# A change to a kernel

A Trainium2 kernel in raw Bass. Each change is traced through the code before it is run; then its result is given, and at the end why.

## The inputs

From the reference program:

~~~python
D_MODEL = 1024
BATCH = 1
SEQ = 512
DEPTH = 1
CHUNK = 64
MIX_WIDTH = D_MODEL
ATTN_WIDTH = MIX_WIDTH // 2
N_HEADS = 8
HEAD_DIM = ATTN_WIDTH // N_HEADS
POOL_WIDTH = MIX_WIDTH - ATTN_WIDTH
POOL_WINDOWS = (2, 4, 8, 16)
N_POOL_GROUPS = len(POOL_WINDOWS)
POOL_GROUP = POOL_WIDTH // N_POOL_GROUPS
IN_WIDTH = 3 * ATTN_WIDTH + N_HEADS + POOL_WIDTH
D_FF = -(-(8 * D_MODEL) // (3 * 256)) * 256
Q_BLOCK = 128
EPS = 1e-6
DEPTH_2 = 2
ROPE_THETA = 500000.0
NORM_EPS = 1e-6
N_MIXERS = 2
DA_HEADS = 8
DA_HEAD_DIM = D_MODEL // (2 * DA_HEADS)
DA_ROT = DA_HEAD_DIM // 4
MLA_HEADS = 16
MLA_Q_RANK = 384
MLA_KV_RANK = 256
MLA_NOPE = 64
MLA_ROPE = 32
MLA_V = 64
FFN_HIDDEN = 2816
CONV_WIDTH = 3
N_DA_LAYERS = (DEPTH_2 + N_MIXERS - 1) // N_MIXERS
N_MLA_LAYERS = DEPTH_2 // N_MIXERS
_drawn_inputs = setup_inputs
def setup_inputs(seed=0):
    out = dict(first_inputs(seed))
    for name, value in second_inputs(seed + 1).items():
        if name != "x":
            out[name + "_2"] = value
    return out
def setup_inputs(seed=0):
    import zlib
    import numpy as np
    out = dict(_drawn_inputs(seed))
    spreads = {}
    factors = {'attn_norm_g_2': 4.182,
     'ffn_norm_g_2': 6.633,
     'da_lam_q1_2': 8.0,
     'da_subln_g_2': 7.915,
     'mla_q_norm_g_2': 21.463,
     'mla_kv_norm_g_2': 23.728,
     'ffn_conv_b_2': 6.418,
     'final_norm_g_2': 32.286}
    for name, (base, spread) in spreads.items():
        noise = np.random.default_rng([zlib.crc32(name.encode()), seed]).standard_normal(out[name].shape)
        drawn = base * np.exp(spread * noise) if base else spread * noise
        out[name] = __import__('jax').numpy.asarray(drawn.astype(out[name].dtype))
    for name, factor in factors.items():
        out[name] = (out[name] * factor).astype(out[name].dtype)
    return out
~~~

## The kernel

This version passes the check below. Parts that the changes do not touch are left out, as marked.

~~~python
from contextlib import ExitStack
import concourse.bass as bass
from concourse import mybir
P = 128
S = 512
D = 1024
SLOT = 1024
FW = 528
EPS = 1e-6
PARTS = (range(0, 4), range(4, 8), range(8, 11))
BIG = float(2.0 ** 100)
F32 = mybir.dt.float32
# ... lines 13 to 16 left out
C_ID, C_MA, C_MC, C_ONE = 0, 128, 256, 384
# ... lines 18 to 23 left out
V_N1, V_N2, V_FG, V_AN, V_FN, V_PS, V_QN, V_KN, V_SL, V_CV = 0, 8, 16, 24, 40, 56, 60, 63, 65, 66
V_END = 66 + 352
LN_EXP = "natural_log_exp_and_others"
NT, NFS, NB, NRAW, NSP = 34, 9, 8, 2, 3
STN = 8
WAIT = "wait"
SIGNALS = {
# ... lines 31 to 37 stand in the diff
    "diag": {"dve": 1}, "over": {"pe": 1}, "over_copy": {"act": 1},
    "tok_qk": {"act": 1}, "tok_q": {"act": 1}, "tok_k": {"act": 1}, "tok_lat": {"act": 1}, "tok_f": {"act": 1},
    "rope": {"pool": 3}, "heads": {"pe": 1},
    "key_row": {"act": 1}, "score": {"pe": 1}, "max": {"dve": 1}, "exp": {"act": 1},
    "p_one": {"dve": 2}, "p_two": {"dve": 4}, "turn": {"pe": 1}, "value": {"pe": 1},
    "o_sq": {"act": 1}, "o_copy": {"act": 1}, "o_scale": {"dve": 1},
    "gate_in": {"dve": 2}, "gate_exp": {"act": 2}, "gate_log": {"dve": 1}, "gate_sum": {"pe": 1},
    "gate_base": {"dve": 1}, "gate_rows": {}, "gate_cq": {"act": 1},
    "scaled": {"dve": 1}, "silu": {"act": 1}, "tap2": {"act": 1}, "tap1": {"dve": 1}, "tap0": {"dve": 1},
    "prod": {"dve": 1}, "u_zero": {"pool": 1}, "window": {"pool": 1}, "ramp": {"pool": 1}, "less": {"dve": 1},
    "fg_cols": {"dve": 1}, "settle": {"dve": 1}, "lam_in": {"dve": 1}, "lam_exp": {"act": 1}, "lam": {"dve": 3},
# ... lines 49 to 53 left out
        self.kind = kind
        for name, value in fields.items():
            object.__setattr__(self, name, value)
class Group:
    done = turned = False
# ... lines 59 to 62 left out
        self.i, self.free, self.ready = i, [], []
class Ring:
    def __init__(self, n):
        self.fr = [Slot(i) for i in range(n)]
    def get(self):
        s = self.fr.pop(0)
        s.ready = []
        return s
    def put(self, s, *done):
        s.free = list(done)
        self.fr.append(s)
class Engine:
    def __init__(self, e):
        self.e, self.past = e, {}
    def wait_ge(self, sem, count):
        if self.past.get(id(sem), 0) < count:
            self.past[id(sem)] = count
            self.e.wait_ge(sem, count)
def counts(items):
    out = []
    for x in items:
        if isinstance(x, list):
            out += counts(x)
        elif x is not None:
            out.append(x)
    return out
LAG = {"pe": 100.0, "act": 40.0, "dve": 40.0, "pool": 120.0}
HIDDEN = {"pe": 0.0, "act": 85.0, "dve": 80.0, "pool": 0.0}
PATIENCE = {"pe": 100.0, "act": 60.0, "dve": 60.0, "pool": 0.0}
def width_of(ap):
    n = 1
    for x in ap.shape[1:]:
        n *= x
    return n
def takes(kind, eng, f):
    def mm(n):
        return max(110.0, n / 2.19)
    def act(n, cols=0):
        return 170.0 + 93.0 * cols + 0.83 * n
    def dve(n):
        return 150.0 + 1.04 * n
# ... lines 104 to 109 stand in the diff
            return 3 * mm(512)
        if kind == "score":
            return (3 if f["gate"] is None else 4) * mm((f["i"] + 1) * P) + 62
        if kind == "value":
            return 3 * sum(mm(n * P) for n in range(1, 5))
        if kind == "turn":
            return 110.0 * (f["i"] + 1)
        if kind == "sums":
            return 450.0 * len(f["xs"])
        return {"gate_sum": 2500.0, "vec": 150.0}.get(kind, 440.0)
    if eng == "act":
        if kind in ("hi", "square"):
            return act(width_of(f["src"]), 0 if isinstance(f["scale"], float) else 1)
        if kind == "exp":
# ... lines 124 to 143 stand in the diff
        return 5000.0 if width_of(f["v1"]) == 256 else 2100.0
    return {"acc": 1595.0, "window": 1250.0, "kpe_copy": 1130.0, "k_zero": 520.0, "ramp": 220.0}.get(kind, 120.0)
def build(nc, a, out):
    with ExitStack() as ctx:
        def sb(name, shape, dt):
            return ctx.enter_context(nc.sbuf_tensor(name, shape, dt))
        def sem(name):
            return ctx.enter_context(nc.semaphore(name))
        XT = sb("XT", [P, 8, S], F32)
        RAW = sb("RAW", [P, NRAW, SLOT], F32)
        WH = sb("WH", [P, NSP, SLOT], F32R)
        WL = sb("WL", [P, NSP, SLOT], F32R)
        CN = sb("CN", [P, C_END], F32)
        RC = sb("RC", [P, 384], F32R)
        VEC = sb("VEC", [P, V_END], F32)
        TOK = sb("TOK", [P, 4, 672], F32)
        FS = sb("FS", [P, NFS, FW], F32)
        R = sb("R", [P, NT, S], F32R)
        KT = sb("KT", [P, 16, S], F32R)
        PT = sb("PT", [P, 2, 20 * P], F32R)
        SM = sb("SM", [P, 640], F32)
        BK = [ctx.enter_context(nc.psum_tensor(f"bk{i}", [P, S], F32)) for i in range(NB)]
        on = {f"{kind}_{eng}": sem(f"{kind}_{eng}") for kind, engs in SIGNALS.items() for eng in engs}
        s_raw = [sem(f"s_raw{i}") for i in range(NRAW)]
        s_x = [sem(f"s_x{i}") for i in range(4)]
        s_id, s_n1, s_cv, s_cn, s_st, s_tri, s_lm, s_c, s_fin = (sem(n) for n in (
            "s_id", "s_n1", "s_cv", "s_cn", "s_st", "s_tri", "s_lm", "s_c", "s_fin"))
        s_out = [sem(f"s_out{i}") for i in range(8)]
        IDN, ONES = CN[:, C_ID:C_ID + P], CN[:, C_ONE:C_ONE + P]
        IDR, MASK_C, MASK_H = RC[:, 0:P], RC[:, P:2 * P], RC[:, 2 * P:3 * P]
        def col(c):
            return VEC[:, c:c + 1]
        steps, made, newest = [], {}, {}
# ... lines 177 to 184 left out
        strands, ready_at, free_at = [], {}, dict.fromkeys(LAG, 0.0)
# ... lines 186 to 204 left out
        def step(kind, **fields):
            return kind, fields
# ... lines 207 to 214 left out
        serial, hot = [0], []
        def spawn(gen, rank=1):
            serial[0] += 1
            strands.append(Strand(gen, (rank, serial[0])))
            return strands[-1]
# ... lines 220 to 248 left out
        tiles, fsl, banks = Ring(NT), Ring(NFS), Ring(NB)
        taken = {"gemm": 0, "one": 0}
        cap = {"gemm": NB, "one": 4, "kept": 0}
        def bank(use="one"):
            while not banks.fr or taken[use] >= cap[use]:
                yield None
            taken[use] += 1
            b = banks.get()
            b.use = use
            return b
        def put_bank(b, *done):
            taken[b.use] -= 1
            banks.put(b, *done)
# ... lines 262 to 271 left out
        def fill(pair, n=0):
            while len(tiles.fr) < 2 + n:
                yield None
            pair.h, pair.l = tiles.get(), tiles.get()
            return pair
        queue = []
        def ticket():
            t = Group()
            queue.append(t)
            return t
        def fill_by(t, pairs):
            while queue[0] is not t:
                yield None
            for p in pairs:
                yield from fill(p, cap["kept"])
            queue.pop(0)
# ... lines 288 to 300 stand in the diff
        def chunk(nk, width, *pieces):
            chunks.append((nk, width, pieces))
        def wap(w, r0, nk, c0, cw):
            return w[r0:r0 + nk * P, c0:c0 + cw].rearrange("(t p) c -> p t c", p=P)
        w_in, w_out = a["w_in"][0], a["w_out"][0]
        w_gate, w_up, w_down = a["w_gate"][0], a["w_up"][0], a["w_down"][0]
# ... lines 307 to 315 stand in the diff
                    chunk(n, 264, (0, wap(w, k * P, n, vo + g * 256, 256)), (256, wap(w, k * P, n, extra, 8)))
            else:
                for k in (0, 4):
                    chunk(4, 256, (0, wap(w, k * P, 4, vo + g * 256, 256)))
        def plan_rows(w, r0, nk):
            for c in (0, 512):
                for k in range(0, nk, 2):
                    chunk(2, 512, (0, wap(w, r0 + k * P, 2, c, 512)))
        def plan_last_rows(w, r0):
            for k in (0, 1):
                chunk(1, 1024, (0, wap(w, r0 + k * P, 1, 0, 1024)))
        def plan_ffn(part, pieces, down):
            for fb in PARTS[part]:
                for k in range(0, 8, 2):
# ... lines 330 to 336 stand in the diff
        plan_rows(w_out, 0, 2)
        chunk(4, 128, (0, a["w_pool"][0].rearrange("g c d -> c g d")))
        plan_rows(w_out, 512, 4)
        plan_last_rows(w_out, 256)
        for part in range(len(PARTS)):
            plan_ffn(part, ((w_gate, 0), (w_up, 0)), w_down)
        for g in range(4):
            plan_qk(qkv, g, 0, 1024)
# ... lines 345 to 352 left out
        for k in range(0, 8, 2):
            chunk(2, 512, (0, wap(m_in, k * P, 2, 0, 512)))
        for k in (0, 4):
            chunk(4, 160, (0, wap(m_in, k * P, 4, 512, 160)))
        for g in range(4):
            chunk(2, 384, (0, wap(uq, 0, 2, g * 384, 384)))
            chunk(1, 384, (0, wap(uq, 256, 1, g * 384, 384)))
            if g == 2:
                plan_rows(m_o, 0, 2)
            chunk(2, 512, (0, wap(ukv, 0, 2, g * 512, 512)))
# ... lines 363 to 367 left out
        landed, lands, w_split, w_low, w_used = [], {}, {}, {}, {}
        raw_cnt = [0] * NRAW
        for n, (nk, width, pieces) in enumerate(chunks):
            raw_cnt[n % NRAW] += 16 * len(pieces)
            landed.append(raw_cnt[n % NRAW])
        at, wires = [0], [0.0]
        def coming(n, t):
            nk, width, _ = chunks[n]
            wires[0] = max(wires[0], t) + nk * width * P * 4 / 190.0
            ready_at[id(s_raw[n % NRAW]), landed[n]] = wires[0] + 2500.0
        def high_weights(which):
            for n in which:
# ... lines 380 to 392 stand in the diff
                    coming(n + NRAW, at_time(lo.dve))
        def weights():
            n = at[0]
            at[0] += 1
            while n not in w_low:
                yield None
            return n, chunks[n][0], w_low[n].dve
        def newest_use():
            return w_used[at[0] - 1]
        def gemm_f(X, nk_total, nm, evict, m0=0):
            bk, k = [None] * nm, 0
            while k < nk_total:
                n, nk, split = yield from weights()
                xs = [X[k + j] for j in range(nk)]
                while any(x.ready is None for x in xs):
                    yield None
                for m in range(nm):
                    if bk[m] is None:
                        bk[m] = yield from bank("gemm")
                    st = yield step("gemm_f", n=n, m=m, bank=bk[m].i, xs=[(x.h.i, x.l.i) for x in xs], start=k == 0,
                                    stop=k + nk == nk_total, after=counts([split, *[x.ready for x in xs], *(bk[m].free if k == 0 else [])]))
# ... lines 414 to 418 left out
        def gemm_t(X, nk_total, width, evict):
            bk, k = [None] * 4, 0
            while k < nk_total:
                n, nk, split = yield from weights()
# ... lines 423 to 425 left out
                for t in range(4):
                    if bk[t] is None:
                        bk[t] = yield from bank("gemm")
                    st = yield step("gemm_t", n=n, t=t, bank=bk[t].i, width=width, xs=[(x.h.i, x.l.i) for x in xs], start=k == 0,
                                    stop=k + nk == nk_total, after=counts([split, *[x.ready for x in xs], *(bk[t].free if k == 0 else [])]))
                    if t == 3:
                        w_used[n] = st.pe
                    if k + nk == nk_total:
                        spawn(evict(t, bk[t], st.pe))
                k += nk
        def root(x, n, inv_d, after):
            v, l, y, c, o = (small(n) for _ in range(5))
            st = yield step("root_in", x=x, v=v, inv_d=inv_d, after=counts(after))
# ... lines 439 to 441 left out
        class Norm:
            rooted = spread = b = None
            shut, uses, squared = False, 0, None
            def __init__(self, g=0, split=True, cols=None, sq_cols=None, bc=True, inv_d=1.0 / D, scaled=False):
                self.inv_d, self.bcast, self.scaled = inv_d, bc, scaled
                self.cols, self.sq_cols, self.g, self.split = cols, sq_cols, g, split
                self.sums = [None, None]
# ... lines 449 to 456 stand in the diff
                    spawn(self.square(f, 1), 2)
# ... lines 458 to 464 stand in the diff
                sq = yield step("square", dst=FS[:, s.i, 0:S], src=XT[:, f, :], scale=sc, after=counts([x_done[f], s.free]))
                self.squared = sq.act
                if self.sums[which] is None:
                    self.sums[which] = (s, sq.act)
                else:
# ... lines 470 to 473 left out
                    st = yield step("acc", acc=FS[:, acc.i, 0:S], x=FS[:, s.i, 0:S], after=counts([before, sq.act]))
                    self.sums[which] = (acc, st.pool)
                    fsl.put(s, st.pool)
                self.whole[which] += 1
            def total(self):
                r = self
                n = 2 if r.sq_cols is not None else 1
# ... lines 481 to 484 left out
                st = yield step("sums", bank=bk.i, xs=[FS[:, s.i, 0:S] for s, _ in accs],
# ... lines 486 to 528 left out
        x_done = [[] for _ in range(8)]
# ... lines 530 to 542 left out
        def last_residual(O, nxt):
            ws, add = [], add_x(nxt)
            for ms in (range(6), range(6, 8)):
                bk = {}
                for k in (0, 1):
                    if len(ws) == k:
                        ws.append((yield from weights()))
                    n, _, split = ws[k]
                    while O[k].ready is None:
                        yield None
                    for m in ms:
                        if k == 0:
                            bk[m] = yield from bank("gemm")
                        st = yield step("gemm_f", n=n, m=m, bank=bk[m].i, xs=[(O[k].h.i, O[k].l.i)], start=k == 0, stop=k == 1,
                                        after=counts([split, O[k].ready, *(bk[m].free if k == 0 else [])]))
                        if k == 1:
                            spawn(add(m, bk[m], st.pe))
                    if m == 7:
                        w_used[n] = st.pe
            for pair in O:
                drop(pair, newest_use())
        def landing(s, t):
            ready_at[id(s), 16] = t
            return (s, 16)
# ... lines 567 to 606 stand in the diff
            put_bank(b, st.act)
            flags.vec = True
        def constants():
            while any(x.ready is None for x in N.X):
                yield None
            yield from vectors(V_N2, 66)
            fsl.put(stg[0], newest["act"])
            yield step("consts", after=[(s_cn, 16)])
            flags.consts = True
            b = yield from bank()
            st = yield step("cvec", bank=b.i, src=FS[0:88, stg[1].i, 0:4 * P], after=counts(b.free))
# ... lines 618 to 630 stand in the diff
        def turn_heads(c0, width, n, after, ups, put):
            b = yield from bank()
            st = yield step("heads", bank=b.i, c0=c0 + n * width, width=width, after=counts([b.free, after]))
            ups.append(st.pe)
            done = yield from put(n, BK[b.i], st.pe)
            put_bank(b, *done)
        def q_tiles(rows, Q):
            def put(n, bank, done):
                lo = yield from split_pair(Q[n], bank[0:rows, :], [done], rows=slice(0, rows))
                return [lo]
            return put
        def k_tiles(base):
            def put(n, bank, done):
                parts, his = [(base + (2 * n + x) * 2, slice(64 * x, 64 * x + 64)) for x in (0, 1)], []
                for i, r in parts:
# ... lines 646 to 652 stand in the diff
        def k_tiles64(base):
            def put(n, bank, done):
                i = base + 2 * n
                while i not in lat.k:
                    yield None
                lo = yield from halves(KT[0:64, i, :], KT[0:64, i + 1, :], bank[0:64, :], [done], None, kfree[i] + kfree[i + 1])
                kready[i] = [lo, lat.k[i]]
                return [lo]
            return put
        def attention(groups, kind, lag):
# ... lines 663 to 667 left out
            state.scored = state.turned = state.headed = 0
            state.halves = {}
            def key_rows(G, h, u):
                while u > state.scored + 2 or not (flags.consts and G.gated) or not tiles.fr:
                    yield None
                ck = tiles.get()
                st = yield step("key_row", dst=R[:, ck.i, :], src=G.ck, head=G.h0 + h, after=counts([ck.free, G.ck_done]))
# ... lines 675 to 741 left out
            def values(n):
# ... lines 743 to 747 left out
                pair = G.O[h if kind == "da" else h // 2]
# ... lines 749 to 762 left out
                O = BK[b.i]
# ... lines 764 to 782 left out
                else:
                    rows = slice(64 * odd, 64 * odd + 64)
# ... lines 785 to 825 left out
        def qkv_group(G, g, N, kind, spent, prior=None, before=None, between=None):
# ... lines 827 to 889 left out
        def gates():
# ... lines 891 to 908 left out
            cut = yield from split_pair(c, BK[b.i][0:8, :], [st.pe], rows=slice(0, 8))
# ... lines 910 to 966 left out
        def mix():
            n, nk, split = yield from weights()
# ... lines 969 to 1040 left out
        def settle(N):
# ... lines 1042 to 1047 left out
        def lam_sums():
            s = yield from fslot()
            emit("lam_load", i=s.i, after=counts(s.free))
            ready_at[id(s_lm), 64] = free_at["dve"] + 4000.0
            ls, subg = small(4), small(1)
            st = yield step("lam_in", i=s.i, ls=ls, after=[(s_lm, 64)])
            fsl.put(s, st.dve)
            st = yield step("lam_exp", ls=ls, after=[st.dve])
            st = yield step("lam", ls=ls, subg=subg, after=[st.act])
            for G in Gs:
                G.nlam, G.subg = ls[:, 3:4], subg
# ... lines 1059 to 1119 left out
        def mla_group(G, g, prior, before):
# ... lines 1121 to 1164 left out
            spawn(turn_in())
            for n in range(4):
                spawn(turn_k(n))
                spawn(turn_q(n))
# ... lines 1169 to 1173 left out
            if g == 3:
                for pair in CX:
                    drop(pair, newest_use())
        fgg = small(8)
        def products():
            cap["gemm"], cap["kept"] = 5, 3
            spawn(gates(), 0)
            yield from qkv_group(A0, 0, N, "fg", False)
            attention([A0, A1], "fg", 2)
            yield from qkv_group(A1, 1, N, "fg", False, A0)
# ... lines 1184 to 1189 stand in the diff
            yield from residual(MX, 4)
            N2 = Norm(g=V_N2)
            spawn(gates_over())
            cap["gemm"] = 6
            yield from last_residual(A1.O, N2)
            st = yield step("fg_cols", dst=fgg, after=[])
            cap["gemm"], cap["kept"] = NB, 0
            last = Group()
            def da_norm():
                last.n = Norm(cols=fgg, sq_cols=VEC[:, V_FG:V_FG + 8])
                return last.n
# ... lines 1201 to 1207 stand in the diff
                prior, before = (Gs[g - 1] if g else A1), (Gs[g - 2] if g > 1 else None)
                yield from qkv_group(Gs[g], g, ND, "da", g == 3, prior, before, first_part() if g == 2 else None)
            for g in (1, 2):
                yield from till(Gs[g])
                yield from residual(Gs[g].O, 2)
            N3 = Norm(g=V_FN)
            cap["gemm"] = 6
            yield from last_residual(Gs[3].O, N3)
            cap["gemm"] = NB
# ... lines 1217 to 1221 left out
            cap["gemm"] = 5
            for f in range(5):
                spawn(turn_lat(f), 0)
            spawn(latents(), 0)
            spawn(kpe(), 0)
            yield from gemm_t(NM.X, 8, 512, ev_lat(NM, 0, 512))
            yield from gemm_t(NM.X, 8, 160, ev_lat(NM, 512, 160))
# ... lines 1229 to 1255 left out
        def one_out(NL, t, c, g):
            b = yield from bank()
            st = yield step("out_turn", t=t, c=c, bank=b.i, after=counts([b.free, *x_done[4 * c:4 * c + 4]]))
            o = yield from fslot()
            st = yield step("out_scale", dst=FS[:, o.i, 0:S], bank=b.i, r=NL.r[:, t:t + 1], g=FS[:, g.i, 0:S],
                            after=counts([st.pe, o.free, NL.rooted]))
            put_bank(b, st.dve)
            emit("out_store", t=t, c=c, src=FS[:, o.i, 0:S], after=[st.dve])
            fsl.put(o, (s_out[2 * t + c], 16))
        spawn(products(), 3)
        run()
        assert at[0] == len(chunks)
        def sync_program(e):
            w = Engine(e)
            def load(n):
                nk, width, pieces = chunks[n]
                dst = RAW[:, n % NRAW, 0:nk * width].rearrange("p (t c) -> p t c", c=width)
                for o, src in pieces:
                    e.dma_start(dst[:, :, o:o + src.shape[2]], src).then_inc(s_raw[n % NRAW], 16)
            x = a["x"][0]
            xq = x.rearrange("(t p) c -> p t c", p=P)
# ... lines 1277 to 1284 stand in the diff
            for name in ("norm1_g", "norm2_g", "final_g", "attn_norm_g_2", "ffn_norm_g_2", "pool_scale", "mla_q_norm_g_2",
                         "mla_kv_norm_g_2", "da_subln_g_2"):
                v = a[name].rearrange("(t p) -> t p", p=P) if name == "final_g" else a[name].rearrange("l (t p) -> (l t) p", p=P)
                if r0:
                    e.dma_start(FS[r0:r0 + v.shape[0], stg[0].i, 0:P], v).then_inc(s_st, 16)
                r0 += v.shape[0]
# ... lines 1291 to 1297 left out
            for st in steps:
                if st.kind == "load":
                    w.wait_ge(*st.of.dve)
                    load(st.n)
# ... lines 1302 to 1307 left out
                elif st.kind == "gate_rows":
                    for done in st.after:
                        w.wait_ge(*done)
                    for r0, src, dst in st.rows:
                        e.dma_start(FS[r0:29 + r0:4, dst, 0:S], R[0:8, src, :].bitcast(F32)).then_inc(s_c, 16)
# ... lines 1313 to 1317 left out
                elif st.kind == "fin_load":
                    for done in st.after:
                        w.wait_ge(*done)
                    for c in (0, 1):
                        src = a["final_norm_g_2"][512 * c:512 * c + 512].partition_broadcast(P)
                        e.dma_start(FS[:, st.at[c], 0:S], src).then_inc(s_fin, 16)
# ... lines 1324 to 1330 left out
        def tensor_program(e):
# ... lines 1332 to 1339 left out
            for st in steps:
                k = st.kind
                if k == "gemm_f":
                    for done in st.after:
                        w.wait_ge(*done)
                    nk, width, _ = chunks[st.n]
                    m, top = st.m * P, len(st.xs) - 1
                    wh, wl = (x[:, st.n % NSP, 0:nk * width].rearrange("p (t c) -> p t c", c=width) for x in (WH, WL))
                    for j, (xh, xl) in enumerate(st.xs):
                        mm = three(BK[st.bank][:, :], wh[:, j, m:m + P], wl[:, j, m:m + P], R[:, xh, :], R[:, xl, :],
                                   st.start and j == 0, st.stop and j == top)
                    mm.then_inc(on["gemm_f_pe"], 1)
                elif k == "gemm_t":
                    for done in st.after:
                        w.wait_ge(*done)
                    nk, width, _ = chunks[st.n]
                    t, top = slice(st.t * P, st.t * P + P), len(st.xs) - 1
                    wh, wl = (x[:, st.n % NSP, 0:nk * width].rearrange("p (t c) -> p t c", c=width) for x in (WH, WL))
                    dst = BK[st.bank][:, 0:st.width]
                    for j, (xh, xl) in enumerate(st.xs):
                        e.matmul(dst, R[:, xh, t], wh[:, j, :], start=st.start and j == 0, stop=False)
                        e.matmul(dst, R[:, xl, t], wh[:, j, :], start=False, stop=False)
                        mm = e.matmul(dst, R[:, xh, t], wl[:, j, :], start=False, stop=st.stop and j == top)
                    mm.then_inc(on["gemm_t_pe"], 1)
                elif k == "mix":
                    for done in st.after:
# ... lines 1366 to 1371 stand in the diff
                    for t in range(4):
                        mm = turn(BK[st.bank][:, t * P:t * P + P], st.src[t])
                    mm.then_inc(on["x_turn_pe"], 1)
                elif k == "vec":
                    for done in st.after:
                        w.wait_ge(*done)
                    turn(BK[st.bank][:, 0:st.hi], st.src, CN[0:st.hi, C_ID:C_ID + st.hi]).then_inc(on["vec_pe"], 1)
                elif k == "cvec":
# ... lines 1380 to 1382 left out
                    for n in range(4):
                        mm = turn(BK[st.bank][:, 88 * n:88 * n + 88], st.src[:, n * P:n * P + P], CN[0:88, C_ID:C_ID + 88])
                    mm.then_inc(on["cvec_pe"], 1)
# ... lines 1386 to 1388 left out
                elif k == "sums":
                    for done in st.after:
                        w.wait_ge(*done)
                    for n, x in enumerate(st.xs):
                        for t in range(4):
                            mm = e.matmul(BK[st.bank][:, 4 * n + t:4 * n + t + 1], x[:, t * P:t * P + P], ONES[:, 0:1],
                                          start=True, stop=True)
                    mm.then_inc(on["sums_pe"], 1)
                elif k == "over":
                    for done in st.after:
                        w.wait_ge(*done)
                    for t in range(4):
                        mm = e.matmul(BK[st.bank][:, t * P:t * P + P], ONES, st.src[:, t * P:t * P + P], start=True, stop=True)
                    mm.then_inc(on["over_pe"], 1)
                elif k == "heads":
                    for done in st.after:
                        w.wait_ge(*done)
                    for t in range(4):
                        mm = turn(BK[st.bank][0:st.width, t * P:t * P + P], TOK[:, t, st.c0:st.c0 + st.width])
                    mm.then_inc(on["heads_pe"], 1)
# ... lines 1409 to 1421 left out
                elif k == "turn":
                    for done in st.after:
                        w.wait_ge(*done)
                    for j in range(st.i + 1):
                        o = (st.i - j if st.odd else j) * P
                        mm = turn(BK[st.bank][:, o:o + P], st.src[:, j * P:j * P + P])
                    mm.then_inc(on["turn_pe"], 1)
                elif k == "value":
                    for done in st.after:
                        w.wait_ge(*done)
                    for j, (vh, vl, o) in enumerate(st.vs):
                        g0, n = (5 * (3 - j) if st.odd else 6 * j + 1) * P, (4 - j) * P
                        mm = three(BK[st.bank][:, j * P:S], R[:, vh, o:o + P], R[:, vl, o:o + P], PT[:, 0, g0:g0 + n],
                                   PT[:, 1, g0:g0 + n], j == 0, j == 3)
                    mm.then_inc(on["value_pe"], 1)
                elif k == "gate_sum":
# ... lines 1438 to 1440 left out
                    for n in range(4):
                        mm = e.matmul(BK[st.bank][0:8, n * P:S], st.lf[:, 8 * n:8 * n + 8], st.tri[:, 0:S - n * P],
                                      start=n == 0, stop=n == 3)
                    mm.then_inc(on["gate_sum_pe"], 1)
                elif k == "out_turn":
                    for done in st.after:
                        w.wait_ge(*done)
                    for f in range(4):
                        mm = turn(BK[st.bank][:, f * P:f * P + P], XT[:, 4 * st.c + f, st.t * P:st.t * P + P])
                    mm.then_inc(on["out_turn_pe"], 1)
        def vector_program(e):
# ... lines 1452 to 1454 left out
            for st in steps:
# ... lines 1456 to 1462 left out
                elif k == "lo":
                    for done in st.after:
                        w.wait_ge(*done)
                    high = st.high.bitcast(F32)
                    if st.scale is None:
                        e.tensor_tensor(st.dst, st.src, high, ALU.subtract).then_inc(on["lo_dve"], 1)
                    else:
                        times_add(st.dst, st.src, st.scale, high, ALU.mult, ALU.subtract).then_inc(on["lo_dve"], 1)
                elif k == "add":
                    for done in st.after:
                        w.wait_ge(*done)
                    e.tensor_tensor(XT[:, st.m, :], BK[st.bank][:, :], XT[:, st.m, :], ALU.add).then_inc(on["add_dve"], 1)
                elif k == "x_copy_v":
                    for done in st.after:
                        w.wait_ge(*done)
                    e.tensor_copy(XT[:, st.f, :], BK[st.bank][:, :]).then_inc(on["x_copy_v_dve"], 1)
# ... lines 1479 to 1483 left out
                elif k == "root_in":
                    for done in st.after:
                        w.wait_ge(*done)
                    e.tensor_scalar(st.v, st.x, st.inv_d, EPS, ALU.mult, ALU.add).then_inc(on["root_in_dve"], 1)
                elif k == "root_out":
# ... lines 1489 to 1494 left out
                    e.tensor_scalar(st.c, st.c, -0.5, 1.5, ALU.mult, ALU.add).then_inc(on["root_out_dve"], 1)
# ... lines 1496 to 1519 left out
                elif k == "max":
                    for done in st.after:
                        w.wait_ge(*done)
                    e.tensor_reduce(st.dst, st.src, AX.X, ALU.max, negate=True).then_inc(on["max_dve"], 1)
# ... lines 1524 to 1529 left out
                elif k == "p_two":
# ... lines 1531 to 1538 left out
                    times_add(st.p1, st.p1, st.rz[:, 0:1], st.p2, ALU.mult, ALU.add).then_inc(on["p_two_dve"], 1)
# ... lines 1540 to 1543 left out
                elif k == "gate_in":
# ... lines 1545 to 1548 left out
                    e.tensor_tensor(z3, f3, st.bf.unsqueeze(1).to_broadcast([P, 4, 8]), ALU.add).then_inc(on["gate_in_dve"], 1)
# ... lines 1550 to 1555 left out
                elif k == "gate_base":
                    for done in st.after:
                        w.wait_ge(*done)
                    e.tensor_scalar(st.dst, XT[:, 0, :], 0.0, CN[:, st.c:st.c + 1], ALU.mult, ALU.add).then_inc(on["gate_base_dve"], 1)
# ... lines 1560 to 1563 left out
                elif k == "tap1":
                    for done in st.after:
                        w.wait_ge(*done)
                    times_add(st.dst, st.src, st.c, st.dst, ALU.mult, ALU.add).then_inc(on["tap1_dve"], 1)
                elif k == "tap0":
                    for done in st.after:
                        w.wait_ge(*done)
                    times_add(st.dst, st.src, st.c, st.dst, ALU.mult, ALU.add).then_inc(on["tap0_dve"], 1)
# ... lines 1572 to 1581 left out
                elif k == "settle":
                    for done in st.after:
                        w.wait_ge(*done)
                    times_add(XT[:, st.f, :], XT[:, st.f, :], col(V_FG + st.f), st.bc, ALU.mult, ALU.mult).then_inc(on["settle_dve"], 1)
# ... lines 1586 to 1592 left out
                elif k == "lam":
# ... lines 1594 to 1597 left out
                    e.tensor_scalar(st.ls[:, 3:4], st.ls[:, 2:3], -0.2, None, ALU.add).then_inc(on["lam_dve"], 1)
                    e.tensor_scalar(st.subg, col(V_SL), 0.8, None, ALU.mult).then_inc(on["lam_dve"], 1)
# ... lines 1600 to 1614 left out
        def scalar_program(e):
# ... lines 1616 to 1620 left out
            e.dma_start(FS[0:8, stg[0].i, 0:P], a["norm1_g"].rearrange("l (t p) -> (l t) p", p=P)).then_inc(s_n1, 16)
            e.preload_act_table_set(LN_EXP)
            for at_step, st in enumerate(steps):
                k = st.kind
                if k == "whi":
                    nk, width, _ = chunks[st.n]
                    r, s, m = st.n % NRAW, st.n % NSP, nk * width
                    w.wait_ge(s_raw[r], landed[st.n])
# ... lines 1629 to 1631 left out
                elif k == "hi":
                    for done in st.after:
                        w.wait_ge(*done)
                    e.activation(st.dst, st.src, ACT.Copy, scale=st.scale).then_inc(on["hi_act"], 1)
                elif k == "x_copy_a":
                    for done in st.after:
                        w.wait_ge(*done)
                    e.activation(XT[:, st.f, :], BK[st.bank][:, :], ACT.Copy).then_inc(on["x_copy_a_act"], 1)
                elif k == "vec":
                    w.wait_ge(*st.pe)
                    e.activation(VEC[:, st.lo:st.hi], BK[st.bank][:, st.lo:st.hi], ACT.Copy).then_inc(on["vec_act"], 1)
# ... lines 1643 to 1651 left out
                elif k == "square":
                    for done in st.after:
                        w.wait_ge(*done)
                    e.activation(st.dst, st.src, ACT.Square, scale=st.scale).then_inc(on["square_act"], 1)
                elif k == "root_exp":
# ... lines 1657 to 1660 left out
                    e.activation(st.y, st.l, ACT.Exp, scale=-0.5).then_inc(on["root_exp_act"], 1)
# ... lines 1662 to 1665 left out
                elif k == "tok_qk":
# ... lines 1667 to 1669 left out
                    e.activation(TOK[:, st.t, 256:512], BK[st.bank][:, 256:512], ACT.Copy, scale=st.rk).then_inc(on["tok_qk_act"], 1)
                elif k == "tok_q":
                    for done in st.after:
                        w.wait_ge(*done)
                    e.activation(TOK[:, st.t, 0:384], BK[st.bank][:, 0:384], ACT.Copy, scale=st.r).then_inc(on["tok_q_act"], 1)
                elif k == "tok_k":
# ... lines 1676 to 1678 left out
                    e.activation(dst, st.src, ACT.Copy, scale=st.r).then_inc(on["tok_k_act"], 1)
                elif k == "tok_lat":
# ... lines 1681 to 1683 left out
                    e.activation(dst, BK[st.bank][:, 0:st.width], ACT.Copy, scale=st.r).then_inc(on["tok_lat_act"], 1)
                elif k == "tok_f":
                    for done in st.after:
                        w.wait_ge(*done)
                    e.activation(st.dst, st.src, ACT.Copy, scale=st.r).then_inc(on["tok_f_act"], 1)
                elif k == "key_row":
# ... lines 1690 to 1692 left out
                    e.activation(st.dst, st.src, ACT.Copy, scale=sel).then_inc(on["key_row_act"], 1)
                elif k == "exp":
                    for done in st.after:
                        w.wait_ge(*done)
                    e.activation(st.dst, st.src, ACT.Exp, scale=1.0, bias=st.bias, accum_out=st.z).then_inc(on["exp_act"], 1)
# ... lines 1698 to 1701 left out
                elif k == "o_copy":
                    for done in st.after:
                        w.wait_ge(*done)
                    e.activation(st.dst, BK[st.bank][:, :], ACT.Copy, scale=st.scale).then_inc(on["o_copy_act"], 1)
                elif k == "gate_exp":
                    for done in st.after:
                        w.wait_ge(*done)
                    e.activation(st.e1, st.e1, ACT.Exp, scale=-1.0).then_inc(on["gate_exp_act"], 1)
# ... lines 1710 to 1721 left out
                elif k == "tap2":
                    for done in st.after:
                        w.wait_ge(*done)
                    e.activation(st.dst, st.src, ACT.Identity, scale=st.scale, bias=st.bias).then_inc(on["tap2_act"], 1)
# ... lines 1726 to 1739 left out
        def gpsimd_program(e):
            w = Engine(e)
            before = None
            for st in steps:
                k = st.kind
                if k == "k_zero":
                    e.memset(KT[st.lo:st.lo + 64, st.i, :].bitcast(F32), 0.0).then_inc(on["k_zero_pool"], 1)
# ... lines 1747 to 1751 left out
                elif k == "acc":
                    for done in st.after:
                        w.wait_ge(*done)
                    e.tensor_tensor(st.acc, st.acc, st.x, ALU.add).then_inc(on["acc_pool"], 1)
                elif k == "rope":
# ... lines 1757 to 1765 left out
                    e.tensor_tensor(st.v2, st.v2, st.t1, ALU.add).then_inc(on["rope_pool"], 1)
# ... lines 1767 to 1770 left out
                elif k == "window":
                    for done in st.after:
                        w.wait_ge(*done)
                    e.tensor_tensor(st.dst, st.x, st.y, ALU.add).then_inc(on["window_pool"], 1)
# ... lines 1775 to 1778 left out
                elif k == "kpe_copy":
# ... lines 1780 to 1782 left out
                    e.tensor_copy(KT[64:96, st.i:st.i + 2, :], KT[64:96, 0:2, :].bitcast(F32)).then_inc(on["kpe_copy_pool"], 1)
# ... lines 1784 to 1836 left out
~~~

## The check

Each version is built for the chip and then run in the instruction-level simulator with its race detector on. The run must end, and the outputs must be finite and agree with the reference within bounds. A version can fail by a data race, a semaphore race, a deadlock, NaN or inf, wrong values, a read of memory that it has not written, or a refusal by the build. The simulator fills memory that was never written with NaN and refuses most reads of bytes that still belong to an earlier tile. The race detector takes semaphore waits and drains, with what follows from them, as order. Queue order serves between TensorE's matmuls and transposes, except in the row-tile case below; on another engine it does not order a compute instruction's write after an earlier compute instruction's read, whatever the distance. It also counts as data races, when nothing orders them, two engines on one PSUM bank and 32-partition quadrant, reads included; two matmuls from different row tiles of one tiling mode into one bank and quadrant; and two Pool instructions in which different Q7 cores both read or both write the same 16 partitions, the cores being counted from each operand's start partition. A wait on an engine's compute instruction covers its earlier compute instructions. Most reads of SBUF or PSUM bytes last written under another tensor's name are refused, padding included.

## Change 1, to the kernel above

~~~diff
--- before.py
+++ after.py
@@ -31,7 +31,7 @@
     "load": {}, "tri_load": {}, "bf_load": {}, "lam_load": {}, "fin_load": {}, "out_store": {},
     "whi": {"act": 1}, "wlo": {"dve": 1}, "hi": {"act": 1}, "lo": {"dve": 1},
     "gemm_f": {"pe": 1}, "gemm_t": {"pe": 1}, "mix": {"pe": 1}, "add": {"dve": 1},
-    "x_turn": {"pe": 1}, "x_copy_a": {"act": 1}, "x_copy_v": {"dve": 1},
+    "warm": {"pe": 1}, "x_turn": {"pe": 1}, "x_copy_a": {"act": 1}, "x_copy_v": {"dve": 1},
     "vec": {"pe": 1, "act": 1}, "cvec": {"pe": 1, "act": 1}, "consts": {"act": 1}, "k_zero": {"pool": 1},
     "square": {"act": 1}, "acc": {"pool": 1}, "sums": {"pe": 1}, "root_in": {"dve": 1}, "root_exp": {"act": 2}, "root_out": {"dve": 4},
     "eighth": {"dve": 1}, "both_in": {"dve": 2}, "both_out": {"dve": 2},
@@ -104,6 +104,8 @@
     if eng == "pe":
         if kind == "gemm_f":
             return 3 * len(f["xs"]) * mm(512)
+        if kind == "warm":
+            return mm(512)
         if kind == "gemm_t":
             return 3 * len(f["xs"]) * mm(f["width"])
         if kind == "mix":
@@ -124,20 +126,24 @@
             return act(width_of(f["src"]), 1) + 290
         if kind == "tok_lat":
             return act(f["width"], 1)
-        return {"whi": 1060.0, "tap2": 805.0, "silu": 625.0, "tok_qk": 890.0, "tok_q": 584.0, "tok_k": 482.0, "o_copy": 683.0,
+        if kind == "whi":
+            return 210.0 + 0.83 * f["m"]
+        return {"tap2": 805.0, "silu": 625.0, "tok_qk": 890.0, "tok_q": 584.0, "tok_k": 482.0, "o_copy": 683.0,
                 "key_row": 710.0, "root_exp": 450.0, "lat_sq": 660.0, "consts": 510.0, "vec": 220.0, "cvec": 470.0, "tok_f": 270.0,
                 "gate_exp": 500.0, "lam_exp": 210.0}.get(kind, 600.0)
     if eng == "dve":
         if kind == "lo":
             n = width_of(f["src"])
-            return dve(n) if f["scale"] is None else 1.45 * dve(n) if f["src"].shape[0] == P and n == S else 1.1 * dve(n)
+            return dve(n) if f["scale"] is None else 1.45 * dve(n) if f["from_x"] else 1.1 * dve(n)
         if kind == "max":
             return dve(width_of(f["src"]))
         if kind == "p_one":
             return 190.0 + 230 + 0.54 * width_of(f["p"])
         if kind == "p_two":
             return 420.0 + 440 + 1.55 * width_of(f["p1"])
-        return {"wlo": 1273.0, "add": 682.0, "tap1": 743.0, "tap0": 743.0, "settle": 745.0, "diag": 880.0, "root_in": 165.0,
+        if kind == "wlo":
+            return 175.0 + 1.07 * f["m"]
+        return {"add": 682.0, "tap1": 743.0, "tap0": 743.0, "settle": 745.0, "diag": 880.0, "root_in": 165.0,
                 "root_out": 760.0, "both_in": 370.0, "both_out": 370.0, "eighth": 170.0, "lam_in": 500.0, "lam": 500.0,
                 "gate_in": 400.0, "gate_log": 190.0, "kv_mean": 170.0, "q_root": 170.0, "fg_cols": 160.0}.get(kind, 690.0)
     if kind == "rope":
@@ -288,13 +294,13 @@
         def drop(pair, *done):
             tiles.put(pair.h, *done)
             tiles.put(pair.l, *done)
-        def halves(dst_h, dst_l, src, after, scale=None, free=()):
+        def halves(dst_h, dst_l, src, after, scale=None, free=(), from_x=False):
             hi = yield step("hi", dst=dst_h, src=src, scale=1.0 if scale is None else scale, after=counts([*after, *free]))
-            lo = yield step("lo", dst=dst_l, src=src, high=dst_h, scale=scale, after=[hi.act])
+            lo = yield step("lo", dst=dst_l, src=src, high=dst_h, scale=scale, from_x=from_x, after=[hi.act])
             return lo.dve
-        def split_pair(pair, src, after, scale=None, rows=slice(0, P)):
+        def split_pair(pair, src, after, scale=None, rows=slice(0, P), from_x=False):
             h, l = pair.h, pair.l
-            lo = yield from halves(R[rows, h.i, :], R[rows, l.i, :], src, after, scale, h.free + l.free)
+            lo = yield from halves(R[rows, h.i, :], R[rows, l.i, :], src, after, scale, h.free + l.free, from_x)
             pair.ready = [lo]
             return lo
         chunks = []
@@ -307,9 +313,11 @@
         qkv, da_o = a["da_w_qkv_2"][0], a["da_w_o_2"][0]
         m_in, uq, ukv, m_o = a["mla_w_in_2"][0], a["mla_w_uq_2"][0], a["mla_w_ukv_2"][0], a["mla_w_o_2"][0]
         up2, dn2 = a["ffn_w_up_2"], a["ffn_w_down_2"]
-        def plan_qk(w, g, qo, ko):
-            for k in range(0, 8, 2):
-                chunk(2, 512, (0, wap(w, k * P, 2, qo + g * 256, 256)), (256, wap(w, k * P, 2, ko + g * 256, 256)))
+        def plan_qk(w, g, qo, ko, nks=(2, 2, 2, 2)):
+            k = 0
+            for n in nks:
+                chunk(n, 512, (0, wap(w, k * P, n, qo + g * 256, 256)), (256, wap(w, k * P, n, ko + g * 256, 256)))
+                k += n
         def plan_v(w, g, vo, extra):
             if extra:
                 for k, n in ((0, 3), (3, 3), (6, 2)):
@@ -330,7 +338,7 @@
                     chunk(2, 512, *[(256 * n, wap(w, k * P, 2, o + 256 * fb, 256)) for n, (w, o) in enumerate(pieces)])
             plan_rows(down, PARTS[part][0] * 256, 2 * len(PARTS[part]))
         for g in (0, 1):
-            plan_qk(w_in, g, 0, 512)
+            plan_qk(w_in, g, 0, 512, (2, 2, 2, 2) if g else (1, 1, 2, 2, 2))
             plan_v(w_in, g, 1024, 1536 if g == 0 else 0)
         for k in range(0, 8, 2):
             chunk(2, 512, (0, wap(w_in, k * P, 2, 1544, 512)))
@@ -380,13 +388,13 @@
                 while n >= NSP and n - NSP not in w_used or n >= NRAW and n not in lands:
                     yield None
                 free = [w_used[n - NSP]] if n >= NSP else []
-                w_split[n] = yield step("whi", n=n, after=[(s_raw[n % NRAW], landed[n]), *free])
+                w_split[n] = yield step("whi", n=n, m=chunks[n][0] * chunks[n][1], after=[(s_raw[n % NRAW], landed[n]), *free])
         def low_weights(which):
             for n in which:
                 while n not in w_split:
                     yield None
                 st = w_split[n]
-                lo = w_low[n] = yield step("wlo", n=n, after=[st.act])
+                lo = w_low[n] = yield step("wlo", n=n, m=chunks[n][0] * chunks[n][1], after=[st.act])
                 if n + NRAW < len(chunks):
                     emit("load", n=n + NRAW, of=lo)
                     lands[n + NRAW] = True
@@ -449,8 +457,8 @@
                 self.whole = [0, 0]
                 self.X = [Pair() for _ in range(8)] if split else []
                 spawn(self.total(), 0)
-            def feed(self, f):
-                if self.split:
+            def feed(self, f, made=False):
+                if self.split and not made:
                     spawn(self.make(f))
                 spawn(self.square(f, 0), 2)
                 if self.sq_cols is not None:
@@ -458,7 +466,7 @@
             def make(self, f):
                 yield from fill(self.X[f])
                 sc = self.cols[:, f:f + 1] if self.cols is not None else col(self.g + f)
-                yield from split_pair(self.X[f], XT[:, f, :], x_done[f], sc)
+                yield from split_pair(self.X[f], XT[:, f, :], x_done[f], sc, from_x=True)
             def square(self, f, which):
                 sc = 1.0 if which == 0 else self.sq_cols[:, f:f + 1]
                 s = yield from fslot()
@@ -567,40 +575,49 @@
         stg = [fsl.get() for _ in range(2)]
         xs2 = [fsl.get() for _ in range(4)]
         k_zeros = [emit("k_zero", lo=64 if hh % 2 == 0 else 0, i=s * 8 + hh * 2 + x).pool
-                   for s in range(2) for hh in range(4) for x in range(2)]
+                   for s in range(2) for hh in (1, 0, 3, 2) for x in range(2)]
         kfree = [[k_zeros[-1]] for _ in range(16)]
         kready = [None] * 16
         tok_free = []
         assert [x.i for x in xs2] == list(range(xs2[0].i, xs2[0].i + 4))
         for q in range(4):
-            landing(s_x[q], (5000.0, 8500.0, 12000.0, 13500.0)[q])
-        coming(0, 1700.0)
-        coming(1, 5500.0)
+            landing(s_x[q], (5000.0, 7800.0, 9300.0, 10800.0)[q])
+        landing(s_n1, 4000.0)
+        coming(0, 0.0)
+        coming(1, 0.0)
+        ready_at[id(s_raw[0]), landed[0]], ready_at[id(s_raw[1]), landed[1]] = 5700.0, 6400.0
+        wires[0] = 9000.0
         N = Norm(g=V_N1, scaled=True)
         flags = Group()
         flags.consts = flags.vec = flags.conv = False
+        def warm():
+            st, i = None, 2
+            b = yield from bank("gemm")
+            while not made.get("gemm_t_pe", 0):
+                st = yield step("warm", bank=b.i, i=i, after=[k_zeros[0]])
+            kfree[i].append(st.pe)
+            put_bank(b, st.pe)
         def x_in(f):
             c = f // 4
-            while c and not flags.vec:
-                yield None
             b = yield from bank()
             src = [TOK[:, t, f * P:f * P + P] if c == 0 else FS[:, xs2[t].i, (f - 4) * P:(f - 3) * P] for t in range(4)]
-            st = yield step("x_turn", bank=b.i, src=src, after=counts([b.free, (s_x[f // 2], 16)]))
+            turned = yield step("x_turn", bank=b.i, src=src, after=counts([b.free, (s_x[f // 2], 16)]))
             if f < 4:
-                tok_free.append(st.pe)
+                tok_free.append(turned.pe)
             if f == 7:
                 for x in xs2:
-                    fsl.put(x, st.pe)
-            if f % 2:
-                st = yield step("x_copy_a", f=f, bank=b.i, after=[st.pe])
-                x_done[f] = [st.act]
-            else:
-                st = yield step("x_copy_v", f=f, bank=b.i, after=[st.pe])
-                x_done[f] = [st.dve]
-            put_bank(b, *x_done[f])
+                    fsl.put(x, turned.pe)
             while not flags.vec:
                 yield None
-            N.feed(f)
+            yield from fill(N.X[f])
+            cut = yield from split_pair(N.X[f], BK[b.i][:, :], [turned.pe], col(V_N1 + f))
+            spawn(x_copy(f, b, cut))
+        def x_copy(f, b, cut):
+            st = yield step("x_copy_a" if f % 2 else "x_copy_v", f=f, bank=b.i, after=[cut])
+            x_done[f] = [st.act if f % 2 else st.dve]
+            put_bank(b, *x_done[f])
+            cap["one"] = 4
+            N.feed(f, made=True)
         def vectors(lo, hi):
             b = yield from bank()
             st = yield step("vec", bank=b.i, src=FS[0:hi, stg[0].i, 0:P], lo=lo, hi=hi, after=counts([b.free, (s_n1 if lo == 0 else s_st, 16 if lo == 0 else 128)]))
@@ -618,13 +635,15 @@
             put_bank(b, st.act)
             fsl.put(stg[1], st.act)
             flags.conv = True
+        spawn(vectors(0, V_N2), 0)
+        spawn(warm(), 4)
+        cap["one"] = 3
         for f in range(8):
-            spawn(x_in(f), 0)
-        spawn(vectors(0, V_N2), 0)
+            spawn(x_in(f), 0 if f < 2 else 0.6)
         spawn(constants(), 1)
-        spawn(high_weights(range(1)), 0)
-        spawn(low_weights(range(1)), 0)
-        hot += [spawn(high_weights(range(1, len(chunks))), 2), spawn(low_weights(range(1, len(chunks))), 2)]
+        spawn(high_weights(range(2)), 0)
+        spawn(low_weights(range(2)), 0)
+        hot += [spawn(high_weights(range(2, len(chunks))), 2), spawn(low_weights(range(2, len(chunks))), 2)]
         ptfree = [[], []]
         ST = small(STN * 8)
         kset = [0]
@@ -646,7 +665,7 @@
                     st = yield step("hi", dst=KT[r, i, :], src=bank[r, :], scale=1.0, after=counts([done, kfree[i], kfree[i + 1]]))
                     his.append(st.act)
                 for (i, r), hi in zip(parts, his):
-                    st = yield step("lo", dst=KT[r, i + 1, :], src=bank[r, :], high=KT[r, i, :], scale=None, after=[hi])
+                    st = yield step("lo", dst=KT[r, i + 1, :], src=bank[r, :], high=KT[r, i, :], scale=None, from_x=False, after=[hi])
                     kready[i] = [st.dve]
                 return [st.dve]
             return put
@@ -1184,6 +1203,7 @@
             yield from gemm_f(N.X, 8, 4, ev_pool(N))
             N.free_x(newest_use())
             N.shut = True
+            spawn(lam_sums())
             yield from till(A0)
             yield from residual(A0.O, 2)
             yield from mix()
@@ -1201,7 +1221,6 @@
             yield from ffn(N2, value_plain, da_norm)
             ND = last.n
             spawn(settle(ND))
-            spawn(lam_sums())
             cap["gemm"] = 5
             attention(Gs, "da", 3)
             for g in range(4):
@@ -1277,8 +1296,8 @@
             second = FS[:, xs2[0].i:xs2[0].i + 4, :]
             e.dma_start(TOK[:, :, 0:256], xq[:, :, 0:256]).then_inc(s_x[0], 16)
             load(0)
+            load(1)
             e.dma_start(TOK[:, :, 256:512], xq[:, :, 256:512]).then_inc(s_x[1], 16)
-            load(1)
             e.dma_start(second[:, :, 0:256], xq[:, :, 512:768]).then_inc(s_x[2], 16)
             e.dma_start(second[:, :, 256:512], xq[:, :, 768:1024]).then_inc(s_x[3], 16)
             r0 = 0
@@ -1366,6 +1385,10 @@
                         w.wait_ge(*done)
                     wh, wl = (x[:, st.n % NSP, st.m * P:st.m * P + P] for x in (WH, WL))
                     three(BK[st.bank][:, :], wh, wl, R[:, st.x[0], :], R[:, st.x[1], :], True, True).then_inc(on["mix_pe"], 1)
+                elif k == "warm":
+                    for done in st.after:
+                        w.wait_ge(*done)
+                    e.matmul(BK[st.bank][:, :], KT[0:64, st.i, 0:P], KT[0:64, st.i, :], start=True, stop=True).then_inc(on["warm_pe"], 1)
                 elif k == "x_turn":
                     for done in st.after:
                         w.wait_ge(*done)
~~~

### Trace

1. Hunks in order.
 - SIGNALS gains `warm`, so a semaphore `warm_pe`.
 - `takes` gets time estimates for `warm`, `whi`, `wlo` and `lo`, reading new fields `m` and `from_x`.
 - `halves` and `split_pair` pass `from_x`.
 - `plan_qk` takes `nks`; the first group becomes (1, 1, 2, 2, 2).
 - `whi` and `wlo` carry `m`.
 - `feed` and `make` gain `made` and `from_x`.
 - `k_zero` order becomes hh 1, 0, 3, 2; new strand `warm`; `x_in` splits from PSUM, and `x_copy` fills XT afterwards.
 - Spawn order, bank caps and the first two weight strands change.
 - `lo` in `k_tiles` gains `from_x`.
 - `lam_sums` is spawned earlier.
 - `load(1)` moves ahead of the second x DMA.
 - The tensor program gains the `warm` matmul.

2. Time model. `f["from_x"]` is read only when `scale` is not None. The printed `lo` steps, in `halves` and `k_tiles`, both carry the field, and every `split_pair` goes through `halves`. Both weight steps carry `m`. These numbers steer issue order only.

3. Chunks of the first group. 1+1+2+2+2 = 8 k-tiles of width 512. Chunk 0 fills RAW slot 0 columns 0:512, chunk 1 slot 1. `load` and `gemm_t` use `nk * width`, so 512 columns are written and read. `gemm_t`: k=0 has xs=[X[0]], start true; k=1 xs=[X[1]]; k=2 xs=X[2],X[3]; the last has k=6, nk=2, stop true. All later chunks shift by one index, but slots come from `n % NRAW` and `n % NSP`, and `landed` is computed from the list. `last_residual` holds two chunks out of three split slots, whatever the parity.

4. Weight strands. `high_weights(range(2))` needs no `lands` for n=0,1. `wlo` 0 emits load 2 with `of=lo`, and `wlo` 1 emits load 3. `whi` 2 needs `lands[2]` and uses fresh split slot 2; `whi` 3 waits `w_used[0]`. Each index is handled by exactly one strand. In the sync program `load(1)` follows `load(0)` with its own semaphore `s_raw[1]`, and x part 1 keeps `s_x[1]`. No wait shares an increment.

5. `warm` operands. Does KT[0:64, 2, :] hold written data? The first `k_zero` now has s=0, hh=1, x=0: `lo` is 0 since hh is odd, `i` = 2. So `k_zeros[0]` is exactly the memset of KT[0:64, 2, :], and `after=[k_zeros[0]]` waits for it, through the printed `w.wait_ge(*done)`. Operands: stationary 64x128, moving 64x512, output 128x512 fp32, one 2 KiB bank. Both start at partition 0, and the Trainium skill's one-bank limit is met. The memset writes through a float32 view of the same tensor, so the name is right and the data is zero.

6. `warm` bank. Successive warms rewrite one bank from one row tile, on TensorE alone, where queue order serves. `put_bank(b, st.pe)` makes the next user wait. `kfree[2].append(st.pe)` puts warm's token in the list that the next `k_tiles` write of i=2 waits on; that write goes to rows 64:128 of i=2 in any case. Does `st` stay None? Only if a `gemm_t` is issued before warm's first step. That `gemm_t` needs X[0], which needs DMA estimated at 5000 ns, while warm needs only the first memset.

7. Loop end: `made.get("gemm_t_pe", 0)`. The filling of `made` is left out; the key matches the form of `on`. Bank room: warm 1 plus four gemm banks equals the cap of 5, and 3 are left for "one". `vectors` is spawned ahead of `x_in` at rank 0, so it can take one of the three, with x_in 0 and 1 holding the others. x_in banks wait for `flags.vec`, which `vectors` raises. No circular hold; tiles needed are 16 of 34.

8. `x_in` by hand, f=0. `x_turn` writes the bank; `hi` (ACT) waits `turned.pe`; `lo` (DVE) waits `hi.act`; `x_copy_v` (DVE) waits `cut`, the `lo` token. For f=1 `x_copy_a` waits `cut` too. So ACT and DVE never touch the bank together, and the Trainium skill's collision rule on bank and quadrant is respected. The bank is freed with the copy's token, which follows both reads. `lo` has one PSUM input, the other being R in SBUF, which the Trainium skill allows for VectorE.

9. The scale `col(V_N1 + f)`. VEC is written by ACT at `vec`. `lo` waits on `hi.act`, which covers the earlier ACT write. `hi` is on ACT itself, issued after `vec` because of `flags.vec`, but its printed waits are `turned.pe` and the tile frees. Does anything order the read after the write? Before the change `hi` waited `x_done[f]`, for f=0 a DVE copy that waits only on the turn; that gave no link to `vec_act` either. For f=0 no edge from `vec` is removed here. Whether one exists lies in left-out lines (the emit code, 1643 to 1651); this stays open, but the change does not alter it.

10. XT is now written after X[f] is ready. Readers: `square` waits `x_done[f]`, set in `x_copy` before `N.feed(f, made=True)`. `gate_base` reads XT[:, 0, :] on DVE; its `after` is not printed, but it follows the gate gemm over all eight X, and square 0 on ACT waited for the copy, so later DVE waits on ACT cover it. `made=True` skips `make`, so X[f] is filled once.

11. Release of `xs2` at f == 7. Could the turn of f=6 be issued after that of f=7, so the slots return too early? Both need `s_x[3]`, serial order gives 6 its bank first, and banks return in FIFO order. An inversion would need 6's bank to become free later than 7's; copies alternate ACT and DVE, but they follow `lo` steps serial on DVE, about 750 ns apart. It is possible only under scheduler choices not printed; unlikely. For f < 4, `tok_free` collects every turn.

12. `lam_sums` moved. It reads `col(V_SL)` (column 65), written by `vectors(V_N2, 66)` in `constants`, which starts once all N.X are ready. The spawn comes after the two qkv groups and the pool gemm, tens of microseconds later, and `lam` waits `lam_exp.act`, which covers the ACT write. Its FS slot is released after `lam_in`, which depends only on its DMA, so no strand is held. `Gs` is a build-level name, since `lam_sums` already closes over it.

13. `k_zero` order: the same 16 disjoint regions; `k_zeros[-1]` is still the last, and every `kfree` entry waits on it.

14. Weighing. Each printed wait points to an earlier emitted step, to the same step's TensorE part or to a DMA, so no engine cycle arises. The riskiest new access is the PSUM bank read by `hi`, `lo` and the copy, closed by `after=[hi.act]` and `after=[cut]`; next is warm's KT read, closed by `after=[k_zeros[0]]`. What remains open is the unprinted scheduler (step 11, `made` keys). The forecast is that the version passes.

Verdict before the run: it passes the check (chance of passing: 79 in 100).

### Result

The version passed the check.

## Why change 1 passed

A near version failed with a data race:

~~~text
PsumBankConflict: PSUM bank conflict (core 0): Activation READ(bk1) and the earlier DVE READ(bk1) both use PSUM bank 1, partitions 0-31, and nothing orders them: the earlier instruction is DVE instruction #1 and engine Activation is only synchronized with DVE instructions through #0.
Prior Instruction I-11063 : DVE TensorCopy wait:S[x_turn_pe]>=1 out=[dt.float32@XT_set:[[4096, 128], [1, 512]]] in=[dt.float32@bk1_set:[[512, 128], [1, 512]]]  update:S[x_copy_v_dve]++1
[cut]
~~~

From that version to this one:

~~~diff
--- before.py
+++ after.py
@@ -608,16 +608,14 @@
                 for x in xs2:
                     fsl.put(x, turned.pe)
-            spawn(x_copy(f, b, turned.pe))
             while not flags.vec:
                 yield None
             yield from fill(N.X[f])
             cut = yield from split_pair(N.X[f], BK[b.i][:, :], [turned.pe], col(V_N1 + f))
-            while not x_done[f]:
-                yield None
-            put_bank(b, cut, *x_done[f])
+            spawn(x_copy(f, b, cut))
+        def x_copy(f, b, cut):
+            st = yield step("x_copy_a" if f % 2 else "x_copy_v", f=f, bank=b.i, after=[cut])
+            x_done[f] = [st.act if f % 2 else st.dve]
+            put_bank(b, *x_done[f])
             cap["one"] = 4
-        def x_copy(f, b, turned):
-            st = yield step("x_copy_a" if f % 2 else "x_copy_v", f=f, bank=b.i, after=[turned])
-            x_done[f] = [st.act if f % 2 else st.dve]
             N.feed(f, made=True)
         def vectors(lo, hi):
~~~

The place most easily broken is the PSUM bank of `x_in`. Three instructions on two engines now read it: `hi` (ACT), `lo` (DVE) and the copy into XT, which is ACT for odd `f` and DVE for even `f`. The passing version chains them. `lo` has `after=[hi.act]`, and `x_copy` has `after=[cut]`, where `cut` is the `lo` token. The bank goes back with `put_bank(b, *x_done[f])`, so its next user waits for the last reader.

The near version spawned `x_copy(f, b, turned.pe)` right after the turn, so the copy and `hi` both waited for the TensorE turn and neither waited for the other. The message shows this: the DVE TensorCopy of `bk1` waits `S[x_turn_pe]>=1` and increments `x_copy_v_dve`, while an Activation read of `bk1` has no order against it. The copy is `x_copy_v`, so `f` is even, and in the printed code `hi` is the only Activation read of such a bank before it is given back; the part of the message shown does not print that second instruction.

The deciding rule is that two engines may not use one bank and 32-partition quadrant unordered, reads included. The check and the message state it, and the Trainium skill's PSUM page reports ScalarE-read against VectorE-read raising the collision error on trn2.

The trace in hindsight. The forecast was right, and step 8 decided it: it follows turn, `hi`, `lo`, copy and bank release, and names reads by ACT and DVE as the hazard. The near run confirms that hazard.

Step 9 left open whether the `hi` scale read of VEC is ordered after `vec`; the pass means the detector found no race there. Step 11's inversion of the f=6 and f=7 turns did not fail in this schedule, though the scheduler lines are not printed. Step 7 rested on the unprinted filling of `made`; the build and run ended, so the warm loop stopped. Step 10 inferred the order of `gate_base` without its printed `after`.

To carry over. When a change makes ScalarE and VectorE both read one PSUM bank and 32-partition quadrant, check that the later read waits on the other engine's earlier read, not only on the matmul that filled the bank, and that the bank is released with the last reader's token.
